# A change to a kernel

A Trainium2 kernel in raw Bass. Each change is traced through the code before it is run; then its result is given, and at the end why.

## The inputs

From the reference program:

~~~python
D_MODEL = 1024
BATCH = 1
SEQ = 256
DEPTH = 1
CTX_LEN = 256
GRID_W = 64
D_MIX = D_MODEL
RW_WIDTH = D_MIX // 2
RW_HEAD = 64
RW_HEADS = RW_WIDTH // RW_HEAD
DECAY_LORA = 64
AAA_LORA = 64
MLA_WIDTH = D_MIX - RW_WIDTH
MLA_HEADS = 8
QK_NOPE = 64
QK_ROPE = 32
QK_DIM = QK_NOPE + QK_ROPE
V_HEAD = MLA_WIDTH // MLA_HEADS
Q_LORA = 384
KV_LORA = 256
AXIS_DIM = QK_ROPE // 2
ROPE_THETA = 10000.0
Q_BLOCK = 128
NORM_EPS = 1e-6
LNX_EPS = 64e-5
ATTN_SCALE = QK_DIM ** -0.5
N_SHIFT = 3 * RW_WIDTH + 2 * DECAY_LORA + 2 * AAA_LORA
MLA_LAT = Q_LORA + KV_LORA + QK_ROPE
D_IN = N_SHIFT + RW_WIDTH + MLA_LAT + MLA_WIDTH
SPLITS = (N_SHIFT, N_SHIFT + RW_WIDTH, N_SHIFT + RW_WIDTH + MLA_LAT)
DEPTH_2 = 2
CHUNK = 64
N_META = 16
N_HEADS = 8
N_KV_HEADS = 2
HEAD_DIM = 128
KV_GROUP = N_HEADS // N_KV_HEADS
ATTN_WIDTH = N_HEADS * HEAD_DIM
IDX_HEADS = 8
IDX_DIM = 64
TOPK_MAX = 256
Q_BLOCK_2 = 64
RNN_WIDTH = D_MODEL
RNN_BLOCKS = 8
RNN_BLOCK_DIM = RNN_WIDTH // RNN_BLOCKS
def setup_inputs(seed=0):
    out = dict(first_inputs(seed))
    for name, value in second_inputs(seed + 1).items():
        if name != "x":
            out[name + "_2"] = value
    return out
def setup_inputs(seed=0):
    import zlib
    import numpy as np
    out = dict(_drawn_inputs(seed))
    spreads = {}
    factors = {'rw_w2': 7.85,
     'rw_a0': 3.393,
     'rw_kk': 3.256,
     'rw_ka': 3.158,
     'rw_lnx_g': 2.97,
     'rw_lnx_b': 4.525,
     'mla_q_norm_g': 8.0,
     'mla_kv_norm_g': 5.397,
     'mix_norm_g_2': 2.793,
     'q_norm_g_2': 8.0,
     'k_norm_g_2': 8.0,
     'rnn_ba_2': 8.0,
     'rnn_bx_2': 8.0,
     'conv_dw_b_2': 4.258,
     'conv_ln_g_2': 6.856,
     'conv_ln_b_2': 6.216,
     'ffn_norm_g_2': 4.344}
    for name, (base, spread) in spreads.items():
        noise = np.random.default_rng([zlib.crc32(name.encode()), seed]).standard_normal(out[name].shape)
        drawn = base * np.exp(spread * noise) if base else spread * noise
        out[name] = jnp.asarray(drawn.astype(out[name].dtype))
    for name, factor in factors.items():
        out[name] = (out[name] * factor).astype(out[name].dtype)
    return out
~~~

## The kernel

This version passes the check below. Parts that the changes do not touch are left out, as marked.

~~~python
from contextlib import ExitStack
import numpy as np
import concourse.bass as bass
from concourse import mybir
F32 = mybir.dt.float32
ALU = mybir.AluOpType
ACT = mybir.ActivationFunctionType
AX_X = mybir.AxisListType.X
P = 128
D = 1024
KD = D // P
TX = 256
# ... lines 13 to 17 left out
CH = 64
NCH = T1 // CH
# ... lines 20 to 64 left out
def over(ap, n):
    return ap.unsqueeze(1).broadcast_to((ap.shape[0], n, ap.shape[1]))
def along(ap, n):
    return ap.unsqueeze(2).broadcast_to((ap.shape[0], ap.shape[1], n))
def build(nc, x_h, const0_h, const1_h, const2_h, param1_h, param2_h, meta_h, w1_h, w2_h, out_h):
    with ExitStack() as ctx:
# ... lines 71 to 74 left out
        PS = ctx.enter_context(nc.psum_tensor("PS", [P, 8, 512], F32))
# ... lines 76 to 82 left out
        arena = sb("arena", [P, ARENA])
# ... lines 84 to 101 left out
        def level_mask(d, l):
            i = 6 * d + l
            return H[:, i // 4, META + CH * (i % 4):META + CH * (i % 4) + CH]
# ... lines 105 to 140 left out
        VT, XL = lend(0, NCH, 4, CH), lend(4, 5, 2, 4, CH)
        ZW, AS = lend(9, 2, 2, 2, 4, CH), lend(13, 2, 4, CH)
        P1 = [lend(14, 2, 4, CH)] + [cut(at, 2, 4, CH) for at in (11520, 12032, 38144, 38656)]
        RH, BKN = lend(15, 2, 4, CH), cut(24832, 2, 2, 4, 128)
        MKA, MRB, MRK = cut(26880, 2, 2, 4, CH), cut(27904, 2, 2, 4, CH), cut(28928, 2, 2, 4, CH)
        ST, US, SP = cut(29952, 2, 2, 4, CH), cut(6912, 2, 4, CH), cut(7424, 2, 4, CH)
# ... lines 147 to 217 left out
        SCAN_COUNTS = dict(
            a_made=NCH, a_kept=NCH, first_masked=NCH, first_ready=NCH, b_made=NCH, b_kept=NCH, t_made=NCH, t_kept=NCH, xl_ready=5 * NCH, z_ready=4 * NCH,
            p_made=5 * NCH, p_kept=5 * NCH, dz_made=5 * NCH, dw_made=4 * NCH, w_ready=4 * NCH, bk_ready=NCH, v_made=NCH, rh_made=NCH - 1, rh_kept=NCH, yv_made=NCH // 2,
            u_made=NCH, u_kept=NCH, sv_made=NCH - 1, s_made=NCH - 1, s_kept=NCH - 1, sp_ready=NCH - 2, y_made=NCH // 2,
            y_kept=NCH // 2, r_made=NCH // 2, r_kept=NCH // 2, zf_ready=NCH, sums_made=NCH, exps_made=NCH, prepared=NCH)
        SCAN = [dict(zip(SCAN_COUNTS, zeroed[d * len(SCAN_COUNTS):])) for d in range(2)]
# ... lines 224 to 232 left out
        def halves(h):
            return slice(64 * h, 64 * h + 64)
# ... lines 235 to 241 left out
        for i in range(14):
            WIN_TILES.append((P, T1, USH[:, i % 4, :], ACT.Copy))
        for i in range(4):
            WIN_TILES.append((P, TX, REST[:, i, :], ACT.Silu))
        for i in range(3):
            WIN_TILES.append((P, TX, REST[:, 4 + i, :], ACT.Copy))
        for i in range(2):
            WIN_TILES.append((P, T1, KVL[:, i, :], ACT.Copy))
        WIN_TILES.append((32, T1, KVL[64:96, 2, :], ACT.Copy))
        for i in range(4):
            WIN_TILES.append((P, TX, REST[:, 7 + i, :], ACT.Silu))
        def keep_mla(act, j):
# ... lines 254 to 257 left out
            nc.scalar.activation(PTM[:, h % 2, :, P * t:P * t + P],
                                 PS[:, 6 + j % 2, :].rearrange("p (s q) -> p s q", s=4),
                                 ACT.Copy).then_inc(mpt_kept, 1)
        def mla_product(pe, h):
# ... lines 262 to 264 left out
            else:
                pe.wait_ge(SCAN[h]["exps_made"], 1)
            for s in range(4):
                last = nc.tensor.matmul(PS[halves(h % 2), h % 2, 0:TX], VM[:, s, 64 * h:64 * h + 64],
                                        PTM[:, h % 2, s, :], start=s == 0, stop=s == 3)
            last.then_inc(mo_made, 1)
        def mla_out(dve, h):
            dve.wait_ge(mo_made, h + 1)
            o = REST[halves(h % 2), 7 + h // 2, :]
            nc.vector.tensor_tensor(o, o, PS[halves(h % 2), h % 2, 0:TX], ALU.mult).then_inc(mo_kept, 1)
# ... lines 275 to 298 left out
        def slot_free(sp, n):
            if n < WIN:
                sp.wait_ge(tile_made, n + 1)
            elif n < UQ:
                sp.wait_ge(tile_made, WIN + 2 * (n - WIN) + 2)
            elif n < WO1:
                sp.wait_ge(mv_made, 4)
            elif n < R1:
                sp.wait_ge(x1_made, 2 * (n - WO1) + 2)
            else:
# ... lines 309 to 318 left out
                elif FF_S <= i < DN_S:
                    sp.wait_ge(L["up_made"], B["up_made"] + 2 * ((i - FF_S) // 2) + 2)
                elif i >= DN_S:
# ... lines 322 to 330 left out
        def tensor_layers(pe, l):
# ... lines 332 to 372 left out
            for i in range(8):
# ... lines 374 to 379 left out
                if 2 <= i < 6:
# ... lines 381 to 387 left out
                    for j in range(4):
                        h = 4 * g + j
                        last = mm(PS[:, 4 + j, nk], QIb[halves(h % 2), h // 2, META + P * t:META + P * t + P],
                                  KIb[halves(h % 2), nk], start=True, stop=True)
# ... lines 392 to 427 left out
            R = rounds(l)
            each = 12 // len(R)
            for r, (t, g) in enumerate(R):
# ... lines 431 to 437 left out
                project(GT_S + each * r, GT_M + 2 * each * r, NQ)
# ... lines 439 to 444 left out
                for i in range(1, each):
                    project(GT_S + each * r + i, GT_M + 2 * (each * r + i), NQ)
# ... lines 447 to 522 left out
        def scalar_layers(act, l):
# ... lines 524 to 552 left out
            for i in range(4):
                keep(QI_M + i, QIb[:, i, NQ], ACT.Copy)
            def swap_halves(out, src, n):
                for lo in range(0, src.shape[0], 2 * n):
                    a(out[lo:lo + n], src[lo + n:lo + 2 * n], ACT.Copy, scale=-1.0)
                    last = a(out[lo + n:lo + 2 * n], src[lo:lo + n], ACT.Copy)
                return last
            act.wait_ge(L["made"], B["made"] + KI_M + 1)
            a(WT, PS[64:72, KI_M % 4, NW], ACT.Copy)
            for h in range(2):
                last = a(KIb[halves(h), :], PS[0:64, KI_M % 4, NW], ACT.Copy)
# ... lines 564 to 567 left out
            for i in range(8):
                if i == 1:
                    act.wait_ge(L["wi_made"], B["wi_made"] + 1)
                    a(WI.rearrange("p t h -> p (t h)"), PS[:, 4, 0:16], ACT.Copy).then_inc(L["wi_kept"], 1)
# ... lines 572 to 577 left out
                for f in range(2):
                    m = CV_M + 2 * i + f
                    c = 2 * (i // 2) + f
                    if i % 2 == 0:
                        keep(m, CVA[:, c, 30:], ACT.Copy, nw=NW)
                    else:
                        keep(m, CVG[:, c, :], ACT.Sigmoid, nw=NW)
            for i in range(8):
                keep(Q_M + i, Qb[:, i, NQ], ACT.Copy)
            for i in range(2):
                keep(K_M + i, Kb[:, i, :], ACT.Copy, nw=NW)
# ... lines 589 to 592 left out
            for i in range(2):
                keep(V_M + i, VR[:, i, :], ACT.Copy, nw=NW)
            for i in range(8):
                if i == 7:
                    for t, (_, rows) in enumerate(KT):
                        act.wait_ge(L["v_turned"], B["v_turned"] + t + 1)
                        a(Vb[0:rows, t, :], PS[0:rows, 4 + t, 0:256], ACT.Copy).then_inc(L["v_kept"], 1)
                keep(XR_M + i, XR[:, i, 3:], ACT.Copy, nw=NW)
# ... lines 601 to 628 left out
            R = rounds(l)
            each = 2 * (12 // len(R))
            for r, (t, g) in enumerate(R):
# ... lines 632 to 640 left out
                for i in range(2):
                    keep(GT_M + each * r + i, GT[:, each * r + i, NQ], ACT.Sigmoid)
                act.wait_ge(L["pt_made"], B["pt_made"] + r + 1)
                for j in range(4):
                    h = 4 * g + j
                    whole = sum(n == P for _, n in key_tiles(t))
                    if whole:
                        last = a(PT[:, 0:whole, h, first:first + rows],
                                 PS[:, 4 + j, 0:P * whole].rearrange("p (s q) -> p s q", q=P), ACT.Copy)
                    for s, (_, n) in enumerate(key_tiles(t)):
                        if n < P:
                            last = a(PT[0:n, s, h, first:first + rows], PS[0:n, 4 + j, P * s:P * s + rows], ACT.Copy)
# ... lines 653 to 660 left out
                for i in range(2, each):
                    keep(GT_M + each * r + i, GT[:, each * r + i, NQ], ACT.Sigmoid)
            for h in range(8):
                act.wait_ge(L["o_made"], B["o_made"] + h + 1)
                a(AT[:, h, NQ], PS[:, 4 + h % 4, NQ], ACT.Copy).then_inc(L["o_kept"], 1)
# ... lines 666 to 694 left out
        def vector_layers(dve, l):
# ... lines 696 to 769 left out
            tt(RL[:, :, NQ], RL[:, :, NQ], over(SINR[:, NQ], 4), ALU.mult)
            tt(QIb[:, :, NQ], QIb[:, :, NQ], over(COSR[:, NQ], 4), ALU.mult)
# ... lines 772 to 817 left out
            for b in range(3):
# ... lines 819 to 822 left out
                tt(TQ[:, 0:n, nw], TQ[:, 0:n, nw], over(sina[:, nw], n), ALU.mult)
                tt(to, to, over(cosa[:, nw], n), ALU.mult)
# ... lines 825 to 851 left out
            R = rounds(l)
            conv_until = (68, 80, 86, 90, 92, 94, 106, 124) if len(R) == 6 else (68, 80, 88, 92, 98, 124)
            conv_work(*conv_until[0:2])
            for r, (t, g) in enumerate(R):
# ... lines 856 to 862 left out
                stt(s, PS[0:rows, 4:8, 0:nk], ATT_SCALE, over(bias, 4), ALU.mult, ALU.add)
# ... lines 864 to 872 left out
                if len(R) == 6:
                    if r == 1:
                        rnn_inputs()
                    elif r in (2, 3):
                        rnn_scan(4 * (r - 2), 4 * (r - 1))
                elif r == 0:
                    rnn_inputs()
                elif r in (1, 2):
# ... lines 881 to 883 left out
        def vector_branches(dve, l):
# ... lines 885 to 889 left out
            for i in range(32):
                b, f = divmod(i, 8)
                if i == 4:
                    dve.wait_ge(L["conv_sum"], B["conv_sum"] + 1)
                    stt(CVG[:, :, NQ], over(PS[:, 4, NQ], 8), -1.0 / D, CVG[:, :, NQ], ALU.mult, ALU.add
# ... lines 895 to 898 left out
                if i == 9:
                    dve.wait_ge(L["conv_root"], B["conv_root"] + 1)
                    tt(CVG[:, :, NQ], CVG[:, :, NQ], over(TQ[:, 0, NQ], 8), ALU.mult).then_inc(L["conv_normed"], 1)
# ... lines 902 to 905 left out
                elif b < 3:
# ... lines 907 to 937 left out
        def scan_values(pe):
            for n in range(NCH):
                for c in range(4):
                    for h in range(2):
                        last = nc.tensor.matmul(PS[halves(1 - h), 4 + n // 2, 256 * (n % 2) + CH * c:256 * (n % 2) + CH * c + CH],
                                                SH[halves(h), 8 + c, CH * n:CH * n + CH], ident[halves(h), halves(h)],
# ... lines 944 to 946 left out
        def chunk_sums(pe, n, banks):
            for q in range(4):
                for d in range(2):
                    c = chunk_at(d, n)
                    t = halves(c % 2)
                    last = nc.tensor.matmul(PS[:, banks[d], P * q:P * q + P], DT[t, d, c // 2, P * q:P * q + P], mask[t, d, :],
                                            start=True, stop=True)
                    if q == 3:
                        last.then_inc(SCAN[d]["sums_made"], 1)
        def chunk_exps(act, n, d, bank):
            S = SCAN[d]
            act.wait_ge(S["sums_made"], n + 1)
            sums = PS[:, bank, :].rearrange("p (c s t) -> p c s t", c=4, s=2)
            nc.scalar.activation(PC[:, d, :, chunk_at(d, n)], sums[:, :, 1, CH - 1 if d == 0 else 0], ACT.Exp, scale=-DECAY)
            nc.scalar.activation(AR[n % 3][:, d].rearrange("p c s t -> p (c s t)"), PS[:, bank, :], ACT.Exp, scale=-DECAY)
            nc.scalar.activation(EX[:, d], sums[:, :, 1, :], ACT.Exp, scale=DECAY).then_inc(S["exps_made"], 1)
        def prepare(dve, n, d):
            v, S, c = nc.vector, SCAN[d], chunk_at(d, n)
            dve.wait_ge(S["exps_made"], n + 1)
            ar = AR[n % 3][:, d]
            v.scalar_tensor_tensor(ar[:, :, 0, :], ar[:, :, 0, :], -1.0,
                                   KK[:, c // 4:8:2, CH * (c % 4):CH * (c % 4) + CH], ALU.mult, ALU.mult)
            v.tensor_tensor(ar[:, :, 1, :], ar[:, :, 1, :], SH[:, 0:4, heads(c)], ALU.mult).then_inc(S["prepared"], 1)
        GROWN = (1, 0)
        def columns(w, l, s):
            return w.rearrange("p (a s b) -> p a s b", s=2, b=1 << l)[:, :, s, :]
# ... lines 973 to 978 stand in the diff
                pe.wait_ge(S["bk_ready"], n + 1)
                if n == 1:
                    pe.wait_ge(S["exps_made"], 2)
                elif n:
                    pe.wait_ge(S["u_kept"], n - 1)
                for q, h in each:
                    a, b, o = AR[n % 3][halves(h), d, q, 0, :], BKF[halves(h), d, q, c, h, :], halves(h)
                    mm(PS[o, 4 * d + 2, heads(q)], a, b, start=True, stop=True)
                    last = mm(PS[o, 4 * d + 2, heads(4 + q)], b, a, start=True, stop=True)
                last.then_inc(S["a_made"], 1)
            def key_products(n):
                w = P if n >= 4 else CH
                for S in SCAN:
                    if n >= 2:
                        pe.wait_ge(S["s_kept"], n - 1)
                for q, h in each:
                    for d in range(2):
                        c, o = chunk_at(d, n), halves(h)
                        last = mm(PS[halves(1 - h), 4 * d + 3, w * q:w * q + w], BKF[o, d, q, c, 1 - h, :],
                                  AR[n % 3][o, d, q, :, :].rearrange("p s t -> p (s t)")[:, 0:w], start=True, stop=True)
                        if (q, h) == (3, 1):
                            last.then_inc(SCAN[d]["b_made"], 1)
            def turn(n, d):
                S, c = SCAN[d], chunk_at(d, n)
                if n < NCH - 1:
                    pe.wait_ge(S["a_kept"], n + 2)
                    pe.wait_ge(S["first_masked"], n + 2)
                else:
                    pe.wait_ge(S["u_kept"], n)
                for q in range(4):
# ... lines 1009 to 1035 stand in the diff
                    pe.wait_ge(S["y_kept"], n - 5)
# ... lines 1037 to 1045 stand in the diff
                    pe.wait_ge(S["b_kept"], min(m + 2, NCH))
                    if m:
                        pe.wait_ge(S["s_kept"], m)
                last = mm(PS[halves(h), 4 * d + 3, heads(q)], MKA[o, m % 2, d, q, :], VT[o, chunk_at(d, m), q, :],
                          start=q == 0, stop=m == 0 and q == 3)
                if (q, h) == (3, 1):
                    last.then_inc(S["v_made"], 1)
            def state_part(m, d, q, h):
                S = SCAN[d]
                if (q, h) == (0, 0):
                    pe.wait_ge(S["v_made"], m + 1)
                last = mm(PS[halves(h), 4 * d + 3, heads(q)], AR[m % 3][halves(h), d, q, 0, :],
                          ST[halves(h), m % 2, d, q, :], start=False, stop=q == 3)
                if (q, h) == (3, 1):
                    last.then_inc(S["rh_made"], 1)
            def output_product(n, d, q, h):
                S, c = SCAN[d], chunk_at(d, n)
                if (q, h) == (0, 0):
                    pe.wait_ge(S["w_ready"], 4 * n)
                    if n >= 6:
                        pe.wait_ge(S["y_kept"], n - 5)
                last = mm(PS[halves(h), 4 * d + 1, heads(4 + q)], BKF[halves(h), d, q, c, h, :],
                          AR[n % 3][halves(h), d, q, 1, :], start=True, stop=True)
                if (q, h) == (3, 1):
                    last.then_inc(S["r_made"], 1)
            def right_sides(n):
                m = n - 1
                for q, h in each:
                    if m >= 0:
                        value(m, 0, q, h)
                    if 4 <= n < NCH:
                        output_product(n, 0, q, h)
                for q, h in each:
                    if m >= 0:
                        value(m, 1, q, h)
                    if m >= 1:
                        state_part(m, 0, q, h)
                for q, h in each:
                    if m >= 1:
                        state_part(m, 1, q, h)
                    if 4 <= n < NCH:
                        output_product(n, 1, q, h)
            def solve(m, d):
                S, par = SCAN[d], m % 2
                pe.wait_ge(S["t_kept"], m + 1)
                pe.wait_ge(S["exps_made"], min(m + 3, NCH))
                pe.wait_ge(S["zf_ready"], m + 1)
                pe.wait_ge(S["rh_kept"], m + 1)
                for q, h in each:
                    last = mm(PS[halves(h), 4 * d + 2, heads(q)], ZW[halves(h), par, d, 0, q, :], RH[halves(h), d, q, :],
                              start=True, stop=True)
                    if (q, h) == (3, 1):
                        last.then_inc(S["u_made"], 1)
                    if m < NCH - 1:
                        o = halves(1 - h)
                        last = mm(PS[halves(h), 4 * d + 3, heads(4 + q)], BKN[o, par, d, q, heads(h)],
                                  VT[o, chunk_at(d, m), q, :], start=q == 0, stop=False)
                        if (q, h) == (3, 1):
                            last.then_inc(S["sv_made"], 1)
            def state_step(m, d):
                S = SCAN[d]
                pe.wait_ge(S["sv_made"], m + 1)
                pe.wait_ge(S["u_kept"], m + 1)
                for q, h in each:
                    last = mm(PS[halves(h), 4 * d + 3, heads(4 + q)], BKN[halves(h), m % 2, d, q, heads(h)],
                              US[halves(h), d, q, :], start=False, stop=q == 3)
                last.then_inc(S["s_made"], 1)
            def output_value(m, d, q, h):
                S, o = SCAN[d], halves(1 - h)
                if (q, h) == (0, 0):
                    pe.wait_ge(S["w_ready"], 4 * min(m + 2, NCH))
                    pe.wait_ge(S["r_kept"], min(m - 2, NCH // 2))
                last = mm(PS[halves(h), 4 * d + 1, heads(4 + q)], VT[o, chunk_at(d, m), q, :], MRK[o, m % 2, d, q, :],
# ... lines 1119 to 1121 left out
            def output(m, d, q, h):
                S, par, o = SCAN[d], m % 2, halves(h)
                if (q, h) == (0, 0):
                    pe.wait_ge(S["yv_made"], m - 3)
                    pe.wait_ge(S["u_kept"], m + 1)
                out = PS[o, 4 * d + 1, heads(4 + q)]
                mm(out, ST[o, par, d, q, :], AR[m % 3][o, d, q, 1, :], start=False, stop=False)
                last = mm(out, US[o, d, q, :], MRB[o, par, d, q, :], start=False, stop=q == 3)
                if (q, h) == (3, 1):
                    last.then_inc(S["y_made"], 1)
            def outputs(m):
                for q, h in each:
                    output_value(m, 0, q, h)
                for q, h in each:
                    output_value(m, 1, q, h)
                    output(m, 0, q, h)
            for d in range(2):
                first_products(0, d)
            key_products(0)
# ... lines 1141 to 1175 stand in the diff
                        outputs(m)
                        for q, h in each:
                            output(m, 1, q, h)
        def scalar_scan(act):
            a = nc.scalar.activation
            def q4(bank):
                return bank.rearrange("p (q x) -> p q x", q=4)
            def keep_first(n, d):
                S = SCAN[d]
                act.wait_ge(S["a_made"], n + 1)
# ... lines 1186 to 1226 stand in the diff
                            act.wait_ge(S["y_made"], m - 3)
                            a(YF[:, d, :, heads(c - 4)], q4(PS[:, 4 * d + 1, 256:512]), ACT.Copy).then_inc(S["y_kept"], 1)
        def pool_scan(pool):
            tt = nc.gpsimd.tensor_tensor
            def scale_keys(n, d):
                S, c = SCAN[d], chunk_at(d, n)
                pool.wait_ge(S["exps_made"], n + 1)
                bk = BKF[:, d, :, c, :, :]
                tt(bk, bk, EX[:, d].unsqueeze(2).broadcast_to((P, 4, 2, CH)), ALU.mult).then_inc(S["bk_ready"], 1)
            for d in range(2):
                scale_keys(0, d)
            for n in range(NCH):
                m = n - 1
                for l in range(1, 6):
                    for d in range(2):
                        S = SCAN[d]
                        if l == 1:
                            pool.wait_ge(S["a_kept"], n + 1)
                        if n:
                            pool.wait_ge(S["p_made"], 5 * (n - 1) + l)
                        tt(XL[:, l - 1, d], AS[:, d], over(level_mask(d, l), 4), ALU.mult).then_inc(S["xl_ready"], 1)
                    if l == 2 and 1 <= m < NCH - 1:
                        for d in range(2):
                            S, c = SCAN[d], chunk_at(d, m)
                            pool.wait_ge(S["s_kept"], m)
                            tt(SP[:, d], ST[:, m % 2, d], along(PC[:, d, :, c], CH), ALU.mult).then_inc(S["sp_ready"], 1)
                if n < NCH - 1:
                    for d in range(2):
                        scale_keys(n + 1, d)
        def vector_scan(dve):
            v = nc.vector
            tt, dr = v.tensor_tensor, v.drain
            def q4(bank):
                return bank.rearrange("p (q x) -> p q x", q=4)
            def part(bank, n, s):
                return q4(bank[:, 0:512 if n >= 4 else 256])[:, :, CH * s:CH * s + CH]
            def first_masks(n, d):
                S = SCAN[d]
                dve.wait_ge(S["a_kept"], n + 1)
# ... lines 1266 to 1273 stand in the diff
            def key_products(n, d):
                S = SCAN[d]
                dve.wait_ge(S["b_made"], n + 1)
                if n >= 2:
                    dve.wait_ge(S["v_made"], n - 1)
                last = tt(MKA[:, n % 2, d], part(PS[:, 4 * d + 3, :], n, 0), over(mask[:, d, 0:CH], 4), ALU.mult)
                if n >= 4:
                    if n >= 6:
                        dve.wait_ge(S["y_made"], n - 5)
                    last = tt(MRK[:, n % 2, d], part(PS[:, 4 * d + 3, :], n, 1), over(mask[:, d, CH:P], 4), ALU.mult)
                last.then_inc(S["b_kept"], 1)
            def grown(n, l, d):
                S = SCAN[d]
                dve.wait_ge(S["dz_made"], 5 * n + l)
                z = columns(ZW[:, n % 2, d, 0].rearrange("p q t -> p (q t)"), l, GROWN[d])
                dz = PS[:, 4 * d, 256:384].rearrange("p (a b) -> p a b", b=1 << l)
                tt(z, z, dz, ALU.add).then_inc(S["z_ready"] if l < 5 else S["zf_ready"], 1)
            def grown_turned(n, l, d):
                S = SCAN[d]
                dve.wait_ge(S["dw_made"], 4 * n + l)
                w = columns(ZW[:, n % 2, d, 1].rearrange("p q t -> p (q t)"), l, 1 - GROWN[d])
                dw = PS[:, 4 * d + 1, 0:128].rearrange("p (a b) -> p a b", b=1 << l)
                tt(w, w, dw, ALU.add).then_inc(S["w_ready"], 1)
            def output_part(n, d):
                S = SCAN[d]
                dve.wait_ge(S["r_made"], n - 3)
                tt(MRB[:, n % 2, d], q4(PS[:, 4 * d + 1, 256:512]), over(mask[:, d, CH:P], 4), ALU.mult
                   ).then_inc(S["r_kept"], 1)
            def state(m, d):
                S, c = SCAN[d], chunk_at(d, m)
                dve.wait_ge(S["s_made"], m + 1)
# ... lines 1305 to 1308 left out
                    if m:
                        last = v.scalar_tensor_tensor(to, made, end, SP[:, d, q, :], ALU.mult, ALU.add)
                    else:
                        last = v.tensor_scalar(to, made, end, None, ALU.mult)
                last.then_inc(S["s_kept"], 1)
            for d in range(2):
                for l in range(1, 5):
                    v.memset(columns(P1[l - 1][:, d].rearrange("p q t -> p (q t)"), l, 1 - GROWN[d]), 0.0)
            for d in range(2):
                first_masks(0, d)
            dr()
            for d in range(2):
                first_inverse(0, d)
            for d in range(2):
                key_products(0, d)
# ... lines 1324 to 1338 stand in the diff
                    if l == 2 and n < NCH - 1:
# ... lines 1340 to 1354 stand in the diff
            sp.dma_start(par[:, 0:total(PARAM1)], param1_h).then_inc(params_in, 16)
            sp.dma_start(c0[:, :], const0_h).then_inc(consts_in, 16)
            for n in range(R1):
                if n >= RING:
                    slot_free(sp, n - RING)
                if n == WO1:
                    sp.wait_ge(steps_over, 4)
                sp.dma_start(ring[:, n % RING, :], w1_h[STREAM[n]]).then_inc(slot_in[n % RING], 16)
                if n == WIN + 1:
                    sp.dma_start(low, w1_h[LORA, :, 0:1024]).then_inc(lora_in, 16)
                if n == 1:
                    sp.dma_start(XT, x_h).then_inc(x_in, 16)
                if n == RING - 1:
                    sp.dma_start(cst[:, 0:total(CONST1)], const1_h).then_inc(consts1_in, 16)
                    sp.dma_start(H[:, :, 0:META], meta_h).then_inc(consts2_in, 16)
# ... lines 1370 to 1375 left out
        def _(pe):
            mm = nc.tensor.matmul
            pe.wait_ge(consts_in, 16)
            def decay_products(d):
                for t in range(4):
                    mm(PS[:, 4 + t, :], SH[halves(d), 12, P * t:P * t + P], low[halves(d), 0:512],
# ... lines 1382 to 1385 left out
            def gate_products(d):
                for c in range(4):
                    last = mm(PS[:, 4 + c, :], low[halves(d), 512 + P * c:512 + P * c + P],
                              SH[halves(d), 13, :], start=True, stop=True)
# ... lines 1390 to 1496 left out
            for i in range(19):
                if i < 16:
# ... lines 1499 to 1501 left out
                    elif i >= 2:
# ... lines 1503 to 1554 left out
        def _(act):
# ... lines 1556 to 1564 left out
            for n in range(12):
                act.wait_ge(tile_made, n + 1)
                a(ROWS[0:2, 256 * n:256 * n + 256], PS[0:2, n % 4, 0:256], ACT.Copy).then_inc(tile_kept, 1)
# ... lines 1568 to 1623 left out
            for h in range(8):
                act.wait_ge(mq_made, h + 1)
                a(QM[0:96, h, :], PS[0:96, h % 4, 0:TX], ACT.Copy).then_inc(mq_kept, 1)
            for h in range(8):
                act.wait_ge(mk_made, h + 1)
                a(KM[0:64, h, :], PS[0:64, h % 4, :], ACT.Copy).then_inc(mk_kept, 1)
            for t in range(4):
                act.wait_ge(mv_made, t + 1)
                a(VM[:, t, :], PS[:, t, :], ACT.Copy).then_inc(mv_kept, 1)
            for i in range(NCH // 2):
                act.wait_ge(vt_made, i + 1)
                a(VT[:, 2 * i:2 * i + 2].rearrange("p n c i -> p (n c i)"), PS[:, 4 + i, :], ACT.Copy).then_inc(vt_kept, 1)
            for d in range(2):
                chunk_exps(act, 0, d, d)
# ... lines 1638 to 1660 left out
        def _(pool):
            g = nc.gpsimd
            pool.wait_ge(consts1_in, 16)
            for d in range(2):
                for l in range(6):
                    g.tensor_tensor(level_mask(d, l), lev[:, l, :], mask[:, 1 - d, 0:CH], ALU.mult)
# ... lines 1667 to 1670 left out
            for d in range(2):
                pool.wait_ge(lora_kept, 3 + d)
                for h in range(2):
                    o = halves(h)
# ... lines 1675 to 1680 left out
            for h in range(2):
                o = halves(h)
# ... lines 1683 to 1692 left out
        def _(dve):
# ... lines 1694 to 1709 left out
            tt(SQ1, XT, over(rs, KD), ALU.mult)
# ... lines 1711 to 1749 left out
            for d in range(2):
                dve.wait_ge(gates_scaled, d + 1)
                for h in range(2):
                    o = halves(h)
# ... lines 1754 to 1769 left out
            v.tensor_copy(KM[r, :, :], over(KVL[r, 2, :], 8))
            dve.wait_ge(swap_made, 2)
            for i in range(4):
                q, part = QM[r, 2 * i:2 * i + 2, :], MT1[r, i % 2, :].rearrange("p (h t) -> p h t", h=2)
                tt(part, PS[r, 4 + i, :].rearrange("p (h t) -> p h t", h=2), over(msin[r], 2), ALU.mult)
                tt(q, q, over(mcos[r], 2), ALU.mult)
# ... lines 1776 to 1867 left out
def columns(a):
    a = np.asarray(a)
    return a.reshape(-1, P).T
# ... lines 1871 to 1876 left out
def layout_first(v):
    par = {"norm_g": columns(v["norm_g"]), "ada_b": columns(v["ada_b"]),
           "c": np.stack([v["c"][0].reshape(KD, P), v["c_ctx"].reshape(KD, P)], 1).reshape(16, P).T,
           "mu": columns(v["shift_mu"]), "w0": columns(v["rw_w0"]), "a0": columns(v["rw_a0"]),
           "kk": columns(v["rw_kk"]), "ka": columns(v["rw_ka"]), "rk": columns(v["rw_rk"]),
           "lnx_g": columns(v["rw_lnx_g"]), "lnx_b": columns(v["rw_lnx_b"]), "q_g": columns(v["mla_q_norm_g"]),
           "kv_g": columns(v["mla_kv_norm_g"]), "final_g": columns(v["final_g"])}
# ... lines 1884 to 1892 left out
def layout_layer(v, l):
    g = lambda n: v[n + "_2"][l]
    par = {"mix_g": columns(g("mix_norm_g")), "q_g": columns(g("q_norm_g")), "k_g": columns(g("k_norm_g")),
           "conv_w": g("rnn_conv_w").reshape(4, KD, P).transpose(2, 1, 0).reshape(P, 32),
           "conv_b": columns(g("rnn_conv_b")), "ba": columns(g("rnn_ba")), "bx": columns(g("rnn_bx")),
           "lam": columns(g("rnn_lambda")),
           "dw_w": g("conv_dw_w").reshape(31, KD, P).transpose(2, 1, 0).reshape(P, 248),
           "dw_b": columns(g("conv_dw_b")), "ln_g": columns(g("conv_ln_g")), "ln_b": columns(g("conv_ln_b")),
           "ffn_g": columns(g("ffn_norm_g"))}
# ... lines 1902 to 1937 left out
~~~

## The check

Each version is built for the chip and then run in the instruction-level simulator with its race detector on. The run must end, and the outputs must be finite and agree with the reference within bounds. A version can fail by a data race, a semaphore race, a deadlock, NaN or inf, wrong values, a read of memory that it has not written, or a refusal by the build. The simulator fills memory that was never written with NaN and refuses most reads of bytes that still belong to an earlier tile. The race detector takes semaphore waits and drains, with what follows from them, as order. Queue order serves between TensorE's matmuls and transposes, except in the row-tile case below; on another engine it does not order a compute instruction's write after an earlier compute instruction's read, whatever the distance. It also counts as data races, when nothing orders them, two engines on one PSUM bank and 32-partition quadrant, reads included; two matmuls from different row tiles of one tiling mode into one bank and quadrant; and two Pool instructions in which different Q7 cores both read or both write the same 16 partitions, the cores being counted from each operand's start partition. A wait on an engine's compute instruction covers its earlier compute instructions. Most reads of SBUF or PSUM bytes last written under another tensor's name are refused, padding included.

## Change 1, to the kernel above

~~~diff
--- before.py
+++ after.py
@@ -973,6 +973,8 @@
         def tensor_scan(pe):
             mm = nc.tensor.matmul
             each = [(q, h) for q in range(4) for h in range(2)]
+            def home(d, h):
+                return halves(h if d == 0 else 1 - h)
             def first_products(n, d):
                 S, c = SCAN[d], chunk_at(d, n)
                 pe.wait_ge(S["prepared"], n + 1)
@@ -1009,27 +1011,29 @@
                     last = nc.tensor.transpose(PS[:, 4 * d + 2, P * q:P * q + P],
                                                BKF[:, d, q, c, :, :].rearrange("p s t -> p (s t)"), ident)
                 last.then_inc(S["t_made"], 1)
-            def level(n, l, d):
+            def level(n, l, d, q, h):
                 S = SCAN[d]
-                pe.wait_ge(S["xl_ready"], 5 * n + l)
-                if l > 1:
-                    pe.wait_ge(S["z_ready"], 4 * n + l - 1)
-                else:
-                    pe.wait_ge(S["first_ready"], n + 1)
-                    if n:
-                        pe.wait_ge(S["zf_ready"], n)
-                for q, h in each:
-                    last = mm(PS[halves(h), 4 * d, 32 * q:32 * q + 32], XL[halves(h), l - 1, d, q, :],
-                              columns(ZW[halves(h), n % 2, d, 0, q, :], l, GROWN[d]), start=True, stop=True)
-                last.then_inc(S["p_made"], 1)
-            def grow(n, l, d):
-                S = SCAN[d]
-                pe.wait_ge(S["p_kept"], 5 * n + l)
-                pe.wait_ge(S["w_ready"], 4 * n + l - 1)
-                for q, h in each:
-                    last = mm(PS[halves(h), 4 * d, 256 + 32 * q:288 + 32 * q], ZW[halves(h), n % 2, d, 1, q, :],
-                              columns(P1[l - 1][halves(h), d, q, :], l, GROWN[d]), start=True, stop=True)
-                last.then_inc(S["dz_made"], 1)
+                if (q, h) == (0, 0):
+                    pe.wait_ge(S["xl_ready"], 5 * n + l)
+                    if l > 1:
+                        pe.wait_ge(S["z_ready"], 4 * n + l - 1)
+                    else:
+                        pe.wait_ge(S["first_ready"], n + 1)
+                        if n:
+                            pe.wait_ge(S["zf_ready"], n)
+                last = mm(PS[home(d, h), 4 * d, 32 * q:32 * q + 32], XL[halves(h), l - 1, d, q, :],
+                          columns(ZW[halves(h), n % 2, d, 0, q, :], l, GROWN[d]), start=True, stop=True)
+                if (q, h) == (3, 1):
+                    last.then_inc(S["p_made"], 1)
+            def grow(n, l, d, q, h):
+                S, o = SCAN[d], home(d, h)
+                if (q, h) == (0, 0):
+                    pe.wait_ge(S["p_kept"], 5 * n + l)
+                    pe.wait_ge(S["w_ready"], 4 * n + l - 1)
+                last = mm(PS[halves(h), 4 * d, 256 + 32 * q:288 + 32 * q], ZW[o, n % 2, d, 1, q, :],
+                          columns(P1[l - 1][o, d, q, :], l, GROWN[d]), start=True, stop=True)
+                if (q, h) == (3, 1):
+                    last.then_inc(S["dz_made"], 1)
             def grow_turned(n, l, d):
                 S = SCAN[d]
                 if l == 1 and n >= 6:
@@ -1037,9 +1041,25 @@
                 if l == 2 and n >= 4:
                     pe.wait_ge(S["r_kept"], n - 3)
                 for q, h in each:
-                    last = mm(PS[halves(h), 4 * d + 1, 32 * q:32 * q + 32], P1[l - 1][halves(h), d, q, :],
-                              columns(ZW[halves(h), n % 2, d, 1, q, :], l, 1 - GROWN[d]), start=True, stop=True)
+                    o = home(d, h)
+                    last = mm(PS[o, 4 * d + 1, 32 * q:32 * q + 32], P1[l - 1][o, d, q, :],
+                              columns(ZW[o, n % 2, d, 1, q, :], l, 1 - GROWN[d]), start=True, stop=True)
                 last.then_inc(S["dw_made"], 1)
+            def front(n, l):
+                behind = (n, l - 1) if l > 1 else (n - 1, 5)
+                for q, h in each:
+                    if n < NCH:
+                        level(n, l, 0, q, h)
+                    if behind[0] >= 0:
+                        grow(*behind, 1, q, h)
+                if behind[1] < 5:
+                    grow_turned(*behind, 1)
+            def back(n, l):
+                for q, h in each:
+                    level(n, l, 1, q, h)
+                    grow(n, l, 0, q, h)
+                if l < 5:
+                    grow_turned(n, l, 0)
             def value(m, d, q, h):
                 o, S = halves(1 - h), SCAN[d]
                 if (q, h) == (0, 0):
@@ -1141,35 +1161,30 @@
             for n in range(NCH + 1):
                 m = n - 1
                 for l in range(1, 6):
-                    if n < NCH:
-                        for d in range(2):
-                            level(n, l, d)
+                    if n < NCH or l == 1:
+                        front(n, l)
                     if l == 1 and n < NCH - 1:
                         if n:
                             for d in range(2):
                                 pe.wait_ge(SCAN[d]["t_kept"], n)
                         chunk_sums(pe, n + 1, (2, 6))
-                    if l == 1:
-                        right_sides(n)
                     if l == 2 and m >= 0:
-                        for d in range(2):
-                            solve(m, d)
+                        solve(m, 0)
                     if l == 3 and 0 <= m < NCH - 1:
                         for d in range(2):
                             state_step(m, d)
-                    if l == 3 and n < NCH - 1:
-                        for d in range(2):
-                            first_products(n + 1, d)
                     if l == 4 and n < NCH - 1:
                         key_products(n + 1)
                     if l == 5 and n < NCH:
                         turn(n, 0)
                     if n < NCH:
-                        for d in range(2):
-                            grow(n, l, d)
-                        if l < 5:
-                            for d in range(2):
-                                grow_turned(n, l, d)
+                        back(n, l)
+                    if l == 1:
+                        right_sides(n)
+                    if l == 2 and m >= 0:
+                        solve(m, 1)
+                    if l in (3, 4) and n < NCH - 1:
+                        first_products(n + 1, l - 3)
                     if l == 5 and n < NCH:
                         turn(n, 1)
                     if l == 5 and m >= 4:
@@ -1186,41 +1201,51 @@
                 if n:
                     act.wait_ge(S["xl_ready"], 5 * n)
                 a(AS[:, d], q4(PS[:, 4 * d + 2, 0:256]), ACT.Copy).then_inc(S["a_kept"], 1)
+            def keep_product(n, l, d):
+                S = SCAN[d]
+                act.wait_ge(S["p_made"], 5 * n + l)
+                p = columns(P1[l - 1][:, d].rearrange("p q t -> p (q t)"), l, GROWN[d])
+                a(p, PS[:, 4 * d, 0:128].rearrange("p (a b) -> p a b", b=1 << l), ACT.Copy).then_inc(S["p_kept"], 1)
+            def keep_right_side(m, d):
+                S = SCAN[d]
+                act.wait_ge(S["rh_made"] if m else S["v_made"], m if m else 1)
+                a(RH[:, d], q4(PS[:, 4 * d + 3, 0:256]), ACT.Copy).then_inc(S["rh_kept"], 1)
+            def keep_solved(m, d):
+                S = SCAN[d]
+                act.wait_ge(S["u_made"], m + 1)
+                a(US[:, d], q4(PS[:, 4 * d + 2, 0:256]), ACT.Copy).then_inc(S["u_kept"], 1)
+            def keep_turned(n, d):
+                S = SCAN[d]
+                act.wait_ge(S["t_made"], n + 1)
+                if n >= 2:
+                    act.wait_ge(S["s_made"], n - 1)
+                a(BKN[:, n % 2, d], q4(PS[:, 4 * d + 2, :]), ACT.Copy).then_inc(S["t_kept"], 1)
             for d in range(2):
                 keep_first(0, d)
             for n in range(NCH + 1):
                 m = n - 1
                 for l in range(1, 6):
-                    for d in range(2):
-                        if n < NCH:
-                            S = SCAN[d]
-                            act.wait_ge(S["p_made"], 5 * n + l)
-                            p = columns(P1[l - 1][:, d].rearrange("p q t -> p (q t)"), l, GROWN[d])
-                            a(p, PS[:, 4 * d, 0:128].rearrange("p (a b) -> p a b", b=1 << l), ACT.Copy
-                              ).then_inc(S["p_kept"], 1)
+                    if n < NCH:
+                        keep_product(n, l, 0)
                     if l == 1 and n < NCH - 1:
-                        for d in range(2):
-                            chunk_exps(act, n + 1, d, 4 * d + 2)
+                        chunk_exps(act, n + 1, 0, 2)
+                    if l == 2 and m >= 0:
+                        keep_right_side(m, 1)
+                        keep_solved(m, 0)
+                    if l == 5 and n < NCH:
+                        keep_turned(n, 0)
+                    if n < NCH:
+                        keep_product(n, l, 1)
+                    if l == 1 and n < NCH - 1:
+                        chunk_exps(act, n + 1, 1, 6)
                     if l == 1 and m >= 0:
-                        for d in range(2):
-                            S = SCAN[d]
-                            act.wait_ge(S["rh_made"] if m else S["v_made"], m if m else 1)
-                            a(RH[:, d], q4(PS[:, 4 * d + 3, 0:256]), ACT.Copy).then_inc(S["rh_kept"], 1)
+                        keep_right_side(m, 0)
                     if l == 2 and m >= 0:
-                        for d in range(2):
-                            S = SCAN[d]
-                            act.wait_ge(S["u_made"], m + 1)
-                            a(US[:, d], q4(PS[:, 4 * d + 2, 0:256]), ACT.Copy).then_inc(S["u_kept"], 1)
-                    if l == 3 and n < NCH - 1:
-                        for d in range(2):
-                            keep_first(n + 1, d)
+                        keep_solved(m, 1)
+                    if l in (3, 4) and n < NCH - 1:
+                        keep_first(n + 1, l - 3)
                     if l == 5 and n < NCH:
-                        for d in range(2):
-                            S = SCAN[d]
-                            act.wait_ge(S["t_made"], n + 1)
-                            if n >= 2:
-                                act.wait_ge(S["s_made"], n - 1)
-                            a(BKN[:, n % 2, d], q4(PS[:, 4 * d + 2, :]), ACT.Copy).then_inc(S["t_kept"], 1)
+                        keep_turned(n, 1)
                     if l == 5 and m >= 4:
                         for d in range(2):
                             S, c = SCAN[d], chunk_at(d, m)
@@ -1266,8 +1291,14 @@
                 if n >= 2:
                     dve.wait_ge(S["u_made"], n - 1)
                 tt(ZW[:, n % 2, d, 0], q4(PS[:, 4 * d + 2, 256:512]), over(level_mask(1 - d, 0), 4), ALU.mult)
-                tt(ZW[:, n % 2, d, 1], q4(PS[:, 4 * d + 2, 0:256]), over(level_mask(d, 0), 4), ALU.mult
-                   ).then_inc(S["first_masked"], 1)
+                if d == 0:
+                    last = tt(ZW[:, n % 2, d, 1], q4(PS[:, 4 * d + 2, 0:256]), over(level_mask(d, 0), 4), ALU.mult)
+                else:
+                    for h in range(2):
+                        o = halves(h)
+                        last = tt(ZW[halves(1 - h), n % 2, d, 1], q4(PS[o, 4 * d + 2, 0:256]),
+                                  over(level_mask(d, 0)[o], 4), ALU.mult)
+                last.then_inc(S["first_masked"], 1)
             def first_inverse(n, d):
                 zw = ZW[:, n % 2, d].rearrange("p k q t -> p (k q) t")
                 tt(zw, zw, over(eye, 8), ALU.add).then_inc(SCAN[d]["first_ready"], 1)
@@ -1324,15 +1355,21 @@
             for n in range(NCH + 1):
                 m = n - 1
                 for l in range(1, 6):
+                    if l > 1 and n < NCH:
+                        grown(n, l - 1, 1)
+                        grown_turned(n, l - 1, 1)
+                    elif l == 1 and n:
+                        grown(n - 1, 5, 1)
                     if l == 3 and 0 <= m < NCH - 1:
                         for d in range(2):
                             state(m, d)
+                    if l == 5 and n < NCH - 1:
+                        first_masks(n + 1, 1)
+                        key_products(n + 1, 0)
                     if n < NCH:
-                        for d in range(2):
-                            grown(n, l, d)
+                        grown(n, l, 0)
                         if l < 5:
-                            for d in range(2):
-                                grown_turned(n, l, d)
+                            grown_turned(n, l, 0)
                     if l == 1 and 4 <= n < NCH:
                         for d in range(2):
                             output_part(n, d)
@@ -1340,15 +1377,14 @@
                         for d in range(2):
                             prepare(dve, n + 1, d)
                     if l == 3 and n < NCH - 1:
-                        for d in range(2):
-                            first_masks(n + 1, d)
+                        first_masks(n + 1, 0)
                     if l == 4 and n < NCH - 1:
                         dr()
-                        for d in range(2):
-                            first_inverse(n + 1, d)
+                        first_inverse(n + 1, 0)
                     if l == 5 and n < NCH - 1:
-                        for d in range(2):
-                            key_products(n + 1, d)
+                        dr()
+                        first_inverse(n + 1, 1)
+                        key_products(n + 1, 1)
         block = ctx.enter_context(nc.Block())
         @block.sync
         def _(sp):
~~~

### Trace

1. The hunks, in order.
 - `home(d, h)` is new: half h for d=0, half 1-h for d=1.
 - `level`, `grow`: one (q, h) per call. `level` writes bank 4d, columns 0:128, on `home`. `grow` reads ZW part 1 and P1 on `home` and writes bank 4d, columns 256:384, on half h.
 - `grow_turned`: operands and output (bank 4d+1, columns 0:128) on `home`.
 - `front`, `back`: d=0 runs half a level ahead of d=1.
 - PE loop: `right_sides(n)` moves behind `back(n, 1)`. `solve` and `first_products` are split by d, and `turn(n, 0)` stays ahead of `back`.
 - ACT loop: the same splits, with helpers.
 - `first_masks`: for d=1, W crosses halves.
 - DVE loop: d=1 `grown`/`grown_turned` move into the next l, and masks, inverses and key masks are split by d.

2. Does the half swap keep the data of d=1 together? Head 0, d=1: `first_masks` puts W on partitions 64:128, and Z stays on 0:64. `level` contracts XL and Z on 0:64 and writes PS 64:128. ACT keeps that in P1 on 64:128. `grow` contracts W and P1 on 64:128 and writes 0:64, where Z lives. `grow_turned` stays on 64:128. The values agree.

3. Do different row tiles meet in bank 4? In `level`, output half 1-h comes from row half h. In `grow`, output half h comes from row half 1-h. Every quadrant of bank 4 sees one row tile. In bank 5, `grow_turned` has row half equal to output half, as `output_product` has. No conflict here.

4. Is the crossed mask legal? Inputs are PS on `o` and `level_mask(d, 0)[o]` on `o`, with output on the other half. One input is PSUM and one SBUF, so there are not two SBUF inputs in different quadrants. `last.then_inc` covers the earlier write. `first_inverse(n + 1, 1)` stands behind the second `dr()` at l=5. ZW is fully written.

5. Does `chunk_sums(1, (2, 6))` still find bank 6 free at n=0, now that `level(0, 1, 1)` follows it? `level(0, 1, 0)` waits for `first_ready`[0] >= 1. DVE reaches that after `first_masks(0, 1)` and `dr()`, and that mask had waited for `a_kept`[1] >= 1. Both readers of bank 6 are covered. EX is covered as well: `xl_ready`[0] >= 5n+1 follows both `scale_keys(n, d)` on Pool.

6. Deadlock, middle trip n=4. `front(4, 1)` does `level(4, 1, 0)` and `grow(3, 5, 1)`; the latter needs `p_kept`[1] 20, kept by ACT at (3, 5). DVE starts (4, 1) with `grown(3, 5, 1)`, giving `zf_ready`[1] 4, which `level(4, 1, 1)` in `back` awaits. `solve(3, 0)` needs `rh_kept`[0] 4, which ACT gives at the end of l=1. `solve(3, 1)` needs `rh_kept`[1] 4, given at l=2 ahead of `keep_solved(3, 0)`. At l=5 `turn(4, 1)` needs `first_masked`[1] 6, and DVE issues it after `grown(4, 4, 1)`. On the last trip `front(8, 1)` does only `grow(7, 5, 1)`, matched by the DVE `elif l == 1 and n`. No cycle appears.

7. P1 and W reuse: `keep_product(n, l, d)` waits for `p_made` 5n+l, whose matmul follows the earlier `grow` and `grow_turned` on the PE queue. `grown_turned` waits for `dw_made`, issued after the matching `grow`. ZW of the other parity is guarded by `u_made` n-1 in `first_masks`. These close.

8. Moving `right_sides` changes what surrounds `output_product`. It writes `PS[halves(h), 4 * d + 1, heads(4 + q)]` for 4 <= n < NCH, under `pe.wait_ge(S["w_ready"], 4 * n)`. Before the change, the last `grow_turned` in front of it was (n-1, 4), whose DVE read gives `w_ready` 4n. Now `back(n, 1)` has already issued `grow_turned(n, 1, 0)` into bank 1. Run n=4: `dw_made`[0] becomes 17, and DVE's `grown_turned(4, 1, 0)` then reads bank 1, columns 0:128, and increments `w_ready`[0] to 17. PE goes straight on to `right_sides(4)`.

9. Can another wait order that DVE read before `output_product(4, 0, 0, 0)`? `value(3, 0, 0, 0)` waits for `b_kept`[0] >= 5, given by DVE at (3, 5), and `s_kept`[0] >= 3, given at (3, 3). `output_product` waits for `w_ready`[0] >= 16, also from trip 3; its `y_kept` wait starts at n=6. Nothing reaches 17. So PE writes bank 1 in both halves while DVE may be reading the same bank and quadrants. Columns differ (0:128 against 256:512), but the Trainium skill's PSUM page says a collision is by bank and quadrant, with disjoint columns still colliding.

10. Is the other direction guarded? For d=1, `grow_turned(4, 1, 1)` now sits in `front(4, 2)`, behind `output_product(4, 1)`. DVE's `output_part(4, 1)` reads bank 5 in trip (4, 1), no longer behind `grown_turned(4, 1, 1)`, which has moved to l=2. The guard `if l == 2 and n >= 4` on `r_kept` is tested with l=1 and does not fire. The waits in `front(4, 2)` are `xl_ready`, `z_ready`[0] 17, `p_kept`[1] 21 and `w_ready`[1] 16. The DVE part of these stands before `output_part(4, 1)`. PE's write to bank 5 and that DVE read are unordered too.

11. Later places, briefly: `solve` writes bank 4d+3 only after `rh_kept`; `key_products(n + 1)` waits for both `s_kept` n, and at n=0 the earlier `z_ready` waits follow the DVE prologue reads. `NCH` is at least 8 by the bank use of `scan_values` and the trips with n >= 6, so n=4 is run.

12. Weighing: values, addresses and counts hold, and no hang is found. The missing order in steps 8 and 9 exists on every schedule from n=4, with step 10 a second instance just after it. The forecast is a PSUM bank race between TensorE writes and VectorE reads.

Verdict before the run: it fails with a data race (chance of passing: 4 in 100).

### Result

The version failed with a data race.

~~~text
RaceCondition: Single-core race (core 0)
READ(arena) without proper synchronization with prior op WRITE(arena) which is Pool instruction #40, but this READ is only synchronized with Pool instructions through #39.
Prior Instruction I-10479 :  PL TensorTensor wait:S[zeroed66]>=2 out=[dt.float32@arena_set+20992:[[39168, 128], [1024, 4], [1, 128]]] in=[dt.float32@arena_set+20992:[[39168, 128], [1024, 4], [1, 128]], dt.float32@arena_set+8192:[[39168, 128], [64, 4], [0, 2], [1, 64]]] op=AluOpType.mult  update:S[zeroed49]++1
Current Instruction I-1542 :  PE Matmult out=[dt.float32@PS_set+265728:[[4096, 64], [1, 64]]] in=[dt.float32@arena_set+37632:[[39168, 64], [1, 64]], dt.float32@arena_set+21056:[[39168, 64], [1, 64]]] start_tensor_calc=True stop_tensor_calc=True tile_size=(64, 64) tile_position=(0, 64) 
~~~

## Trying a fix

The reader writes PSUM at 265728 = 64 * 4096 + 7 * 512: bank 7, upper half. It is `key_products(1)`, d=1, (q, h) = (0, 0), reading 21056 = 20992 + 64, inside the chunk that Pool's `scale_keys(1, 1)` (#40) scales in place. By `SCAN_COUNTS`, zeroed49 and zeroed66 are `bk_ready`[1] and `exps_made`[1]. Both `first_products(n + 1, d)`, with their `bk_ready` waits, formerly preceded `key_products(n + 1)`. `if l in (3, 4)` puts d=1's behind it; d=0's covers only #39. AR stays ordered by `w_ready`[1], so `key_products` needs only its own `bk_ready` wait; moving the products would undo the split. Steps 8 to 10 hold too: `output_product(n, 0)` needs `w_ready` 4n+1, and `grow_turned(n, 1, 1)` needs `r_kept`.

~~~diff
--- before.py
+++ after.py
@@ -992,4 +992,5 @@
                 w = P if n >= 4 else CH
                 for S in SCAN:
+                    pe.wait_ge(S["bk_ready"], n + 1)
                     if n >= 2:
                         pe.wait_ge(S["s_kept"], n - 1)
@@ -1039,5 +1040,5 @@
                 if l == 1 and n >= 6:
                     pe.wait_ge(S["y_kept"], n - 5)
-                if l == 2 and n >= 4:
+                if l == 2 - d and n >= 4:
                     pe.wait_ge(S["r_kept"], n - 3)
                 for q, h in each:
@@ -1082,5 +1083,5 @@
                 S, c = SCAN[d], chunk_at(d, n)
                 if (q, h) == (0, 0):
-                    pe.wait_ge(S["w_ready"], 4 * n)
+                    pe.wait_ge(S["w_ready"], 4 * n + 1 - d)
                     if n >= 6:
                         pe.wait_ge(S["y_kept"], n - 5)
~~~

`bk_ready`[1] now orders the scaled keys before their read, and Pool reaches that increment with nothing from PE's l=4. `w_ready` 4n+1 comes from a DVE read whose matmuls `back(n, 1)` has issued; `r_kept`[1] follows `right_sides(n)`, which precedes `front(n, 2)`. No cycle arises, and no count changes. The other bank handovers were recounted and close. The remaining risk is a fault resting on left-out lines or on the crossed mask. Chance of passing: 84 in 100.

The patched version passed the check.

The run confirms that the patched version passes; it was not run on a chip. The patch cures the race: PE now awaits the scaled keys of both directions, the wait for d=0 being already implied. The bank 1 and bank 5 hunks were not run alone, so neither is proven by itself. PE gives up issuing `output_product(n, 0)` beside DVE's read of the turned products; the split by direction stays.

## Why change 1 failed

The rule, that a read needs a semaphore wait or a drain, or what follows from them, to order it after the write, is in the stated check, and the message shows that order missing here. Before the change the `bk_ready` waits of both directions, at l == 3, protected `key_products`, which had none of its own. The Trainium skill's architecture page calls unsynchronised concurrent access a real hazard, so a chip could multiply unscaled keys: real harm, not run.

The trace in hindsight. The outcome was reached by a wrong cause. Steps 8 and 9 decided it, on bank 1 at n=4; the reported race is on SBUF and arises in trip n=0.

Step 11 passed over the spot: "`key_products(n + 1)` waits for both `s_kept` n" concerns only the PSUM output, and the BKF operand was never checked. Step 12's "The forecast is a PSUM bank race between TensorE writes and VectorE reads" named a later fault in place of the one reported; the missing order that it rests on is real.

The hazards of steps 8 to 10 recount correctly: 16 awaited where 17 is needed, and the l=1 guard absent. The patched version has neither, through `4 * n + 1 - d` and `l == 2 - d`. No run shows either racing, as the first check stopped earlier. That the patched version ran to its end agrees with step 6, which the failing run left unsettled.

To carry over. When a wait moves later in an engine's program, list the instructions on that engine that relied on it and now stand ahead of it. Check their SBUF operands as well as their PSUM output, and add a wait where no other wait implies the order.
